# A change to a kernel

A Trainium2 kernel in raw Bass. Each change is traced through the code before it is run; then its result is given, and at the end why.

## The inputs

From the reference program:

~~~python
D_MODEL = 1024
BATCH = 1
SEQ = 256
DEPTH = 2
SSD_HEADS = 16
SSD_HEAD_DIM = 64
SSD_INNER = SSD_HEADS * SSD_HEAD_DIM
SSD_GROUPS = 2
SSD_STATE = 128
SSD_CONV = 4
SSD_CHUNK = 128
SSD_CONV_CH = SSD_INNER + 2 * SSD_GROUPS * SSD_STATE
DT_MIN = 1e-3
DT_MAX = 1e-1
SGU_WIDTH = 1024
SGU_GROUPS = 8
SGU_GROUP_DIM = SGU_WIDTH // SGU_GROUPS
SGU_CHUNK = 128
MLA_HEADS = 16
MLA_Q_RANK = 256
MLA_KV_RANK = 128
MLA_NOPE = 64
MLA_ROPE = 32
MLA_V = 64
MLA_QK = MLA_NOPE + MLA_ROPE
MLA_WIDTH = MLA_HEADS * MLA_V
ATTN_BLOCK = 128
ROPE_BASE = 10000.0
N_BRANCH = 3
IN_SSD = 2 * SSD_INNER + 2 * SSD_GROUPS * SSD_STATE + SSD_HEADS
IN_SGU = 2 * SGU_WIDTH
IN_MLA = MLA_Q_RANK + MLA_KV_RANK + MLA_ROPE
IN_GATE = N_BRANCH * D_MODEL
N_IN = IN_SSD + IN_SGU + IN_MLA + IN_GATE
FFN_DENSE = 2816
N_EXPERTS = 8
TOP_K = 2
FFN_EXPERT = 3584
N_DENSE = (DEPTH + 1) // 2
N_MOE = DEPTH // 2
EPS = 1e-6
LN_EPS = 1e-5
kernel_name = 'hybrid_ssd_sgu_mla_moe_block'
~~~

The reference program's inputs, by name, type and shape:

~~~text
x: float32 [1, 256, 1024]
mix_norm_g: float32 [2, 1024]
w_in: float32 [2, 1024, 8112]
conv_w: float32 [2, 4, 1536]
conv_b: float32 [2, 1536]
dt_bias: float32 [2, 16]
a_log: float32 [2, 16]
d_skip: float32 [2, 16]
ssd_norm_g: float32 [2, 1024]
sgu_ln_g: float32 [2, 1024]
sgu_ln_b: float32 [2, 1024]
sgu_w: float32 [2, 8, 128, 128]
sgu_b: float32 [2, 8, 128]
q_norm_g: float32 [2, 256]
w_uq: float32 [2, 256, 1536]
kv_norm_g: float32 [2, 128]
w_ukv: float32 [2, 128, 2048]
q_head_g: float32 [2, 96]
k_head_g: float32 [2, 96]
w_br_ssd: float32 [2, 1024, 1024]
w_br_sgu: float32 [2, 1024, 1024]
w_br_mla: float32 [2, 1024, 1024]
w_out: float32 [2, 1024, 1024]
ffn_norm_g: float32 [2, 1024]
ffn_w_gate: float32 [1, 1024, 2816]
ffn_w_up: float32 [1, 1024, 2816]
ffn_w_down: float32 [1, 2816, 1024]
router_w: float32 [1, 1024, 8]
moe_w_gate: float32 [1, 8, 1024, 3584]
moe_w_up: float32 [1, 8, 1024, 3584]
moe_w_down: float32 [1, 8, 3584, 1024]
~~~

## The kernel

This version passes the check below. Parts that the changes do not touch are left out, as marked.

~~~python
from contextlib import ExitStack
import concourse.bass as bass
from concourse import mybir
ALU = mybir.AluOpType
ACT = mybir.ActivationFunctionType
F32 = mybir.dt.float32
I32 = mybir.dt.int32
F32R = mybir.dt.float32r
AX = mybir.AxisListType
P = 128
NT = 2
D = 1024
KD = D // P
DEPTH = 2
HEADS = 16
HD = 64
# ... lines 17 to 24 left out
N = 512
# ... lines 26 to 48 left out
def mixer_panels():
# ... lines 50 to 56 left out
    for b, br in enumerate(("ssd", "sgu", "mla")):
        gates = [(f"gate_{br}{n}", "in", C_GATE + D * b + N * n, N) for n in range(2)]
        sums = [(f"br_{br}{n}", br, N * n, N) for n in range(2)]
# ... lines 60 to 62 left out
def psum_jobs():
# ... lines 64 to 74 left out
    j += closing("ssd")
# ... lines 76 to 79 left out
    for kind, i in attention_order():
        if kind != "quarter":
            j += [f"{kind}{i}"]
        elif i[1] == 3:
            j += [f"{i[0]}{t}" for t in range(NT)]
    j += [x for i in BOTH_GATES_FIRST[:4] for x in closing_part("mla", i)]
    j += ["mT00", "mT10"] + closing_part("mla", 4) + ["mT01", "mT11"]
# ... lines 87 to 99 left out
def place_banks():
    bank, turn = {}, 0
    for name in CLAIMS:
        if name[:-1] in PANEL_BANKS:
            bank[name] = PANEL_BANKS[name[:-1]] + int(name[-1])
        elif JOB[name] >= JOB["out00"]:
            bank[name] = (JOB[name] - JOB["out00"]) % 8
        elif name in TURN_BANKS:
            bank[name] = TURN_BANKS[name]
        elif JOB[name] < JOB["kT00"]:
            bank[name] = (JOB[name] + 2) % 8
        elif name.startswith("kT"):
            bank[name] = 2 + (JOB[name] - JOB["kT00"]) % 6
        else:
            bank[name] = 4 + turn % 4
            turn += 1
    return bank
def bank_of(name):
# ... lines 118 to 124 stand in the diff
def closing(br):
    return [x for i in BOTH_GATES_FIRST for x in closing_part(br, i)]
GROUPS = [(0, 4 * q, 4) for q in range(4)] + [(1, 2 * q, 2) for q in range(8)]
QUARTERS = ([("gate_sgu1", 0), ("gate_sgu1", 1)] + [("br_sgu0", r) for r in range(4)] + [("gate_sgu1", 2), ("gate_sgu1", 3)]
            + [("br_sgu1", r) for r in range(4)] + [("gate_mla0", 0), ("gate_mla0", 1)])
def attention_order():
    out = []
    for s in range(len(GROUPS) + 2):
        if s < len(GROUPS):
            out.append(("sc", s))
        out.append(("quarter", QUARTERS[s]))
        if 1 <= s <= len(GROUPS):
# ... lines 137 to 140 left out
def quarters_before():
    out, waiting = {}, ()
    for kind, i in attention_order():
# ... lines 144 to 148 left out
    assert not waiting
# ... lines 150 to 153 left out
assert len(JOB) == len(JOBS)
# ... lines 155 to 159 left out
assert sorted(CLAIMS) == sorted(JOBS)
# ... lines 161 to 171 left out
assert 3 * len(MOE_PANELS) % MOE_RING == 0
ITEM_USES = 3 * len(MOE_PANELS) // MOE_RING
MIXER_HI_SLOTS = 4
# ... lines 175 to 181 left out
def piece_order():
    order, before_job = [], {}
    use_of = {p[0]: use for use, p in enumerate(PANELS)}
    for job in JOBS:
        name, last = job[:-1], job[-1]
# ... lines 187 to 189 left out
        elif job in EARLY_PIECES:
            now = EARLY_PIECES[job]
        elif last == "0" and name in use_of and name not in WHOLE + SPREAD:
# ... lines 193 to 199 left out
assert len(MIXER_PIECES) == len(set(MIXER_PIECES)) == 4 * (len(PANELS) - len(WHOLE))
# ... lines 201 to 203 left out
def pieces_used():
    used, counted = {}, 0
    for c, (use, r) in enumerate(MIXER_PIECES):
# ... lines 207 to 211 left out
        elif name.startswith("xbc"):
# ... lines 213 to 216 left out
USED = pieces_used()
class Split:
    def __init__(self, widths):
        n = len(widths)
        self.widths = widths
        self.order = [("gate", 0), ("up", 0)]
        for i in range(1, n):
            self.order += [("gate", i), ("up", i), ("down", i - 1)]
        self.order += [("down", n - 1)]
        self.at = {x: u for u, x in enumerate(self.order)}
        self.pieces = []
        self.first = []
        for u, (kind, i) in enumerate(self.order):
            self.first.append(len(self.pieces))
            step = D if kind == "down" else KD // 4 * widths[i]
            total = (widths[i] // P if kind == "down" else KD) * (D if kind == "down" else widths[i])
# ... lines 233 to 236 left out
DENSE = Split([w for _, w in DENSE_PANELS])
MOE = Split([w for _, w in MOE_PANELS])
EARLY = 4
STRAIGHT = EXPERTS - 1
BLOCKS_MORE = MAX_ITEMS - EXPERTS
# ... lines 242 to 256 stand in the diff
              "hi_made": len(DENSE.pieces), "lo_made": len(DENSE.pieces)}
DENSE_ADDS.update({name: len(DENSE.widths) for name in ("sg_made", "h_made", "t_full", "hid_hi_made", "hid_made")})
NOTHING = dict.fromkeys(DENSE_ADDS, 0)
CLEARED = dict(NOTHING, hi_made=-EARLY, lo_made=-EARLY)
class Chain:
# ... lines 262 to 268 left out
    def link(self, ins):
        self.mark(ins)
        self.sync()
def hybrid_trunk(nc, A, out):
    with ExitStack() as ctx:
        def sb(name, shape, dt=F32):
            return ctx.enter_context(nc.sbuf_tensor(name, shape, dt))
        x = sb("x", [P, NT, D])
        rows_of = sb("rows_of", [P, EXPERTS, 2], I32)
        hT = sb("hT", [P, KD, NT * P])
        hT_base = nc.sbuf_base - 4 * KD * NT * P
# ... lines 280 to 287 left out
        small = sb("small", [P, 512])
        r_w = sb("r_w", [P, KD, EXPERTS])
# ... lines 290 to 294 left out
        arena_base = nc.sbuf_base - 4 * free
        ps = ctx.enter_context(nc.psum_tensor("ps", [P, 8, N], F32))
        fn_rows = nc.dram_tensor("fn_rows", (NT * P, D), F32, kind="Internal").ap()
        x_rows = nc.dram_tensor("x_rows", ((NT + 1) * P, D), F32, kind="Internal").ap()
        n_pieces = [0]
        def piece(at, *shape):
            n = 1
            for s in shape:
                n *= s
            assert at + n <= free, (at, n, free)
            n_pieces[0] += 1
            v = nc.alloc_sbuf_tensor_at(f"piece{n_pieces[0]}", [P] + list(shape), F32, offset=arena_base + 4 * at)[:]
            return v, at + -(-n // 8) * 8
        slots = [piece(s * SLOT, SLOT)[0] for s in range(MOE_RING)]
        at = RING * SLOT
        at_hT_hi = at
        at += KD * NT * P
        at_conv = at
        kT, _ = piece(at, HEADS, NT * P)
        xin, at = piece(at, 2, 2, NT * P + TAPS - 1)
        xc, at = piece(at, CONV_CHUNKS, NT * P)
        qT, _ = piece(at, HEADS, NT * P)
# ... lines 317 to 324 stand in the diff
        k, at = piece(at, NT, HEADS * QK)
        v, at = piece(at, NT, HEADS, HD)
        prob, _ = piece(at, 2, N)
        probT, _ = piece(at + 2 * N, 2, N)
        lat, _ = piece(at, NT, LAT_DT)
        sgu_wT, _ = piece(at, 8, P)
        mt, at = piece(at, 4, N)
        xn, _ = piece(at, NT, D)
        u, at = piece(at, NT, D)
        vs, at = piece(at, NT, D)
        sgu_raw, _ = piece(at, 8, P)
        cbm, _ = piece(at + 8 * P, 4, P)
        at_yT = at
        yT, at = piece(at, KD, NT * P)
        latT, _ = piece(at, 3, NT * P)
        b_tok, _ = piece(at + 3 * NT * P, 2, P)
        gate, at = piece(at, NT, N)
        prev, _ = piece(at, 2, N)
        xd, _ = piece(at + 2 * N, D)
        merged, at = piece(at, NT, D)
        at_mixer_hi = at
        assert at + MIXER_HI_SLOTS * D <= free
        at = MOE_RING * SLOT
        fn, at = piece(at, NT, D)
        at_sg = at
        sg, at = piece(at, NT, N)
        at_h = at
        h, at = piece(at, NT, N)
        at_xg = at
        xg, at = piece(at, KD, P)
        at_y = at
        rows_, at = piece(at, D)
        pick, at = piece(at, NT, P)
        wpick, at = piece(at, NT, P)
        at_place = at
        at += NT * P
        items, at = piece(at, 8, ITEM_SLOTS * EXPERTS)
        pos_item, at = piece(at, NT, ITEM_SLOTS)
        route, at = piece(at, 12, NT, EXPERTS)
        def over(name, base, at, shape):
            return nc.alloc_sbuf_tensor_at(name, [P] + shape, F32R, offset=base + 4 * at)
        w_lo = [over(f"w_lo{s}", arena_base, s * SLOT, [SLOT]) for s in range(MOE_RING)]
        w_item = items[:, 7, 0:NT * (ITEM_SLOTS + 1)].rearrange("p (t i) -> p t i", t=NT)
        at += NT * ITEM_SLOTS
        y_hi = over("y_hi", arena_base, at_y, [D])
        y_lo = [over("y_lo0", arena_base, at_sg + N, [N]), over("y_lo1", arena_base, at_h + N, [N])]
        place_T = over("place_T", arena_base, at_place, [NT, P])
        xg_lo = over("xg_lo", arena_base, at_xg, [KD, P])
        hT_lo = over("hT_lo", hT_base, 0, [KD, NT * P])
        hT_hi = over("hT_hi", arena_base, at_hT_hi, [KD, NT * P])
        mixer_hi = over("mixer_hi", arena_base, at_mixer_hi, [MIXER_HI_SLOTS, D])
# ... lines 376 to 381 stand in the diff
        xg_hi = over("xg_hi", arena_base, at, [KD, P])
        at += KD * P
        w_hi = over("w_hi", arena_base, at, [HI_SLOTS, D])
        at += HI_SLOTS * D
        found_by, at = piece(at, EXPERTS, NT, 3)
        assert at <= free
        s_at = [0]
        def tiny(n):
            s_at[0] += n
            assert s_at[0] <= 512
            return small[:, s_at[0] - n:s_at[0]]
        def by(ap, **kw):
            (n1, s1), = [(a, b) for a, b in kw.items()]
            return ap.rearrange(f"p (a {n1}) -> p a {n1}", **{n1: s1})
# ... lines 396 to 414 left out
        rsum = by(tiny(32), h=HEADS)
        rinv = by(tiny(32), h=HEADS)
# ... lines 417 to 432 left out
        before = cst("before", P)
# ... lines 434 to 439 left out
        def spread(ap, n):
            return ap.unsqueeze(2).to_broadcast([ap.shape[0], ap.shape[1], n])
# ... lines 442 to 471 left out
        small_in = local("small_in")
        dt_in = local("dt_in")
        S = {name: local(name) for name in (
            "squared", "mean_made", "rooted", "normed", "conv_made", "silu_made", "dt_neg", "dt_log", "a_exp",
            "adt_made", "tail_made", "cs_exp", "xs_made", "xd_made", "decay_made", "mt_made", "y_made", "ysq_made",
# ... lines 477 to 483 stand in the diff
            "first_tile_made", "mean_inverted", "second_normed", "picked", "w_picked", "y_hi_made", "gathered", "xg_made", "xg_hi_made", "xg_lo_made", "wpickT_full", "wpickT_made",
            "y_copied", "scattered", "added", "dt_exp", "table_made", "indexed", "slots_made",
            "logits", "chosen", "ranks", "gap_made", "gap_exp")}
        assert numbers == list(range(numbers[0], numbers[0] + len(numbers)))
        cleared = range(numbers[0], numbers[-1] + 1)
# ... lines 489 to 491 left out
        def passed(eng, name, n):
            L = layer[id(eng)]
            eng.wait_ge(S[name], L * EACH_LAYER[name] + n)
# ... lines 495 to 503 left out
        def piece_free(eng, c):
            if c >= MIXER_HI_SLOTS:
                what, n = USED[c - MIXER_HI_SLOTS]
                if what == "job":
# ... lines 508 to 510 left out
        def mixer_piece(c):
# ... lines 512 to 514 left out
            def cut(ap):
                ap = ap[:, 0:KD * width].rearrange("p (k n) -> p k n", k=KD)
                return ap[:, :, r * P:(r + 1) * P] if name.startswith("xbc") else ap[:, 2 * r:2 * r + 2, :]
            kc, n = (KD, P) if name.startswith("xbc") else (2, width)
            hi = mixer_hi[:, c % MIXER_HI_SLOTS, 0:kc * n].rearrange("p (k n) -> p k n", k=kc)
            return sl, cut(slots[sl]), hi, cut(w_lo[sl])
        def take(eng, name):
            keep_ahead(eng, name)
            job_done(eng, name)
            return ps[:, bank_of(name)]
        def give(name, ins):
            ins.then_inc(bank_free[bank_of(name)], 1)
        def given(eng, name):
            keep_ahead(eng, name)
            b = bank_of(name)
            L = layer[id(eng)]
            eng.wait_ge(bank_free[b], L * bank_uses[b] + BANK_USE[name] + 1)
# ... lines 532 to 540 left out
        def hidden_in(i, tiles):
            return slice(0, 2) if tiles == 2 else slice(i % 2, i % 2 + 1)
# ... lines 543 to 559 left out
        def halves(name):
            return sorted(((t, hh) for t in range(NT) for hh in range(2)), key=lambda x: JOB[f"{name}{x[0]}{x[1]}"])
# ... lines 562 to 578 left out
        def _(sp):
# ... lines 580 to 645 left out
            for e in range(EXPERTS):
                for u in range(len(MOE.order)):
                    s, n = moe_slot(u), u // MOE_RING
                    if e == 0 and n == 0 and s in SLOT_FREE_AFTER:
                        sp.wait_ge(bank_full, (DEPTH - 1) * len(JOBS) + JOB[SLOT_FREE_AFTER[s]] + 1)
# ... lines 651 to 668 left out
        def _(pool):
# ... lines 670 to 672 left out
            pool.memset(small[:], 0.0).then_inc(setup_done, 1)
# ... lines 674 to 708 left out
        def _(pe):
# ... lines 710 to 735 left out
                    last = pe.transpose(b[0:m, at:at + n], a, ident[0:n, 0:n])
                    at += n
                done(last)
            def htile(kk, t):
                return hT[:, kk, t * P:(t + 1) * P]
# ... lines 741 to 746 stand in the diff
                panels_past, pieces_past = past * len(split.order), past * len(split.pieces)
                hidden_past = past * n_panels
                def turn_hidden(i):
                    pe.wait_ge(S["h_made"], before["h_made"] + hidden_past + i + 1)
                    for t in range(tiles):
# ... lines 752 to 754 left out
                for c, (u, at_, n, ends) in enumerate(split.pieces):
                    kind, i = split.order[u]
                    s, width = slot_of(u), split.widths[i]
                    if turn_late and kind == "gate" and i == 1 and at_ == 0:
# ... lines 759 to 766 left out
                    for t in range(tiles):
                        if kind == "down":
                            j = at_ // D
                            a_hi, a_lo = (a[:, hidden_in(i, tiles), :][:, t, j * P:(j + 1) * P] for a in (hid_hi, hid_lo))
                            for half in range(2):
                                cs_ = slice(half * N, (half + 1) * N)
# ... lines 773 to 778 left out
                        else:
                            b = ps[:, (0 if kind == "gate" else 2) + t, 0:width]
                            for j in range(n // width):
                                kk = at_ // width + j
                                a_hi, a_lo = lhs(kk, t)
                                cs_ = slice(j * width, (j + 1) * width)
                                pe.matmul(b, a_hi, hi[:, cs_], start=(kk == 0), stop=False)
                                pe.matmul(b, a_hi, lo[:, cs_], start=False, stop=False)
                                last = pe.matmul(b, a_lo, hi[:, cs_], start=False, stop=(kk == KD - 1))
# ... lines 788 to 790 left out
                    if turn_late and kind == "gate" and i == 1 and at_ == 0:
# ... lines 792 to 808 left out
            for L in range(DEPTH):
# ... lines 810 to 812 left out
                def panel(name):
                    assert PANELS[use[0]][0] == name, (PANELS[use[0]], name)
# ... lines 815 to 819 left out
                    return s, slot_view(s, chunks_of.get(src, KD), width), width
# ... lines 821 to 826 left out
                def project(name, lhs, upto=4, between=None):
                    s, _, width = panel(name)
                    banks = [bank(f"{name}{t}") for t in range(NT)]
                    def quarters(first, end):
                        for r in range(first, end):
                            hi, lo = split_piece()
                            for t in range(NT):
                                b = banks[t][:, 0:width]
                                for j in range(2):
                                    kk = 2 * r + j
                                    a_hi, a_lo = lhs(kk, t)
                                    pe.matmul(b, a_hi, hi[:, j, :], start=(kk == 0), stop=False)
                                    pe.matmul(b, a_hi, lo[:, j, :], start=False, stop=False)
                                    last = pe.matmul(b, a_lo, hi[:, j, :], start=False, stop=(kk == KD - 1))
                                if r == 3:
                                    done(last)
                            if r < 3:
                                last.then_inc(S["mixer_piece_used"], 1)
                            if r == 0:
                                release()
                            if between:
                                between(r)
                        if end == 4:
                            unreleased.append((s, bank_full, L * len(JOBS) + JOB[f"{name}1"] + 1))
                    quarters(0, upto)
                    return quarters
                def close_part(br, i, y, ready, between=None):
                    if i == 1:
                        for t in range(NT):
                            ready(t)
                            for hh in range(2):
                                turn_over(f"yT_{br}{t}{hh}",
                                          [y[:, t, c * P:(c + 1) * P] for c in range(4 * hh, 4 * hh + 4)])
                        return
                    what, n = (("gate", 0), None, ("br", 0), ("gate", 1), ("br", 1))[i]
# ... lines 862 to 871 stand in the diff
                    for t in range(NT):
                        turn_over(f"mT{t}{hh}", [merged[:, t, c * P:(c + 1) * P] for c in range(4 * hh, 4 * hh + 4)])
                def merged_split(hh):
                    for t in range(NT):
                        given(pe, f"mT{t}{hh}")
# ... lines 877 to 884 left out
                if L:
                    stay_awake(16, yT_hi[:].rearrange("p k n -> p (k n)"), bank_of("xbc0"))
                passed(pe, "h_lo_made", 4)
                for n in range(3):
                    s, _, _ = panel(f"xbc{n}")
                    for i in range(2):
                        b = bank(f"xbc{2 * n + i}")
                        for j in range(2):
                            hi, lo = split_piece()
                            o_ = b[:, j * NT * P:(j + 1) * NT * P]
                            for kk in range(KD):
                                pe.matmul(o_, hi[:, kk, :], hT_hi[:, kk, :], start=(kk == 0), stop=False)
                                pe.matmul(o_, lo[:, kk, :], hT_hi[:, kk, :], start=False, stop=False)
                                last = pe.matmul(o_, hi[:, kk, :], hT_lo[:, kk, :], start=False, stop=(kk == KD - 1))
# ... lines 899 to 903 left out
                project("lat", hsplit)
                project("u0", hsplit)
# ... lines 906 to 974 left out
                project("z0", hsplit)
                project("z1", hsplit)
                for i in range(2):
                    turn_over(f"wt{i}", [sgu_raw[:, g, :] for g in range(4 * i, 4 * i + 4)])
                for what, row in (("lng", "ln_g"), ("lnb", "ln_b")):
                    for hh in range(2):
                        b = bank(f"{what}{hh}")
# ... lines 982 to 988 left out
                for i in BOTH_GATES_FIRST:
                    close_part("ssd", i, xh, lambda t: passed(pe, "y_normed", t + 1))
                def turn_heads(w_no, name, src):
                    for t in range(NT):
                        passed(pe, "hnorm_made", t + 1 if w_no == 0 else 3)
# ... lines 994 to 1002 left out
                for t in range(NT):
                    passed(pe, "v_normed", t + 1)
# ... lines 1005 to 1011 left out
                rest_of = {"gate_sgu0": project("gate_sgu0", hsplit, 2)}
                turn_heads(1, "kT", k)
                rest_of["gate_sgu0"](2, 3)
                close_part("sgu", 1, u, u_ready)
# ... lines 1016 to 1018 left out
                for kind, i in attention_order():
                    if kind == "quarter":
# ... lines 1021 to 1027 left out
                        else:
                            rest_of[name] = project(name, hsplit if name.startswith("gate") else ysplit, 1)
                        continue
                    t, h0, nh = GROUPS[i]
                    blocks = t + 1
                    b = bank(f"{kind}{i}")
                    if kind == "sc":
                        keys = blocks * P
                        for j in range(nh):
# ... lines 1037 to 1056 stand in the diff
                turn_merged(1)
                out1 = project("out1", hsplit, 2)
                merged_split(1)
                out0(2, 4)
                release()
# ... lines 1062 to 1070 left out
                if L < 1:
# ... lines 1072 to 1077 left out
                    ffn(DENSE, NT, dense_slot, hsplit, lambda t, half: ps[:, 4 + 2 * t + half], NOTHING,
                        in_first=second_half)
                    release()
            for hh in range(2):
# ... lines 1082 to 1085 left out
                for t in range(NT):
                    for kk in range(4 * hh, 4 * hh + 4):
                        last = pe.matmul(ps[:, 3 * t, 0:EXPERTS], htile(kk, t), r_w[:, kk, :],
                                         start=(kk == 0), stop=(kk == KD - 1))
# ... lines 1090 to 1100 left out
            def gather(picks):
                pe.wait_ge(S["picked"], picks)
                for c in range(KD):
# ... lines 1104 to 1183 left out
        def _(act):
            def copy_out(name, out_ap, in_ap):
                give(name, act.activation(out_ap, in_ap, ACT.Copy))
            def lead(hi, s, at_, n):
                act.activation(hi, slots[s][:, at_:at_ + n], ACT.Copy).then_inc(S["hi_made"], 1)
            def ffn(split, tiles, slot_of, wait_full, before, at_end=None, early=0, past=0, scale=None):
# ... lines 1190 to 1197 left out
                for i, width in enumerate(split.widths):
                    ahead(split.through("gate", i) + AHEAD)
                    wait_panel(act, split, "gate", i, past, before)
# ... lines 1201 to 1218 left out
            for L in range(DEPTH):
                layer[id(act)] = L
                leads = [0]
                def lead_mixer(upto):
                    while leads[0] < min(upto, len(MIXER_PIECES)):
# ... lines 1224 to 1232 left out
                        act.activation(hi, value, ACT.Copy).then_inc(S["mixer_hi_made"], 1)
# ... lines 1234 to 1242 left out
                act.activation(xn[:, 1, :], x[:, 1, :], ACT.Copy, scale=rs[:, 1:2]).then_inc(S["second_normed"], 1)
# ... lines 1244 to 1246 left out
                for t in range(NT):
                    for hh in range(2):
                        given(act, f"ht{t}{hh}")
                        cut = (slice(None), slice(4 * hh, 4 * hh + 4), slice(t * P, (t + 1) * P))
                        act.activation(hT_hi[cut], hT[cut], ACT.Copy).then_inc(S["h_hi_made"], 1)
# ... lines 1252 to 1269 left out
                act.activation(dte, dtv, ACT.Exp).then_inc(S["dt_exp"], 1)
# ... lines 1271 to 1337 left out
                passed(act, "var_made", 1)
                act.activation(lrs, lss, ACT.Sqrt).then_inc(S["vroot_made"], 1)
                passed(act, "hmean_made", 1)
                act.activation(ssh, ssh, ACT.Sqrt).then_inc(S["hroot_made"], 1)
                passed(act, "y_scale_made", 1)
                for t in range(NT):
                    for g in range(2):
                        cut = xh[:, t, g * N:(g + 1) * N]
                        ins = act.activation(cut, cut, ACT.Copy, scale=rsg[:, t, g:g + 1])
# ... lines 1347 to 1349 left out
                def gate_panel(br, n):
# ... lines 1351 to 1353 left out
                    gates.append(f"{br}{n}")
                    for t in range(NT):
                        b = take(act, f"gate_{br}{n}{t}")
                        give(f"gate_{br}{n}{t}", act.activation(gate[:, t, :], b, ACT.Sigmoid))
                gate_panel("ssd", 0)
                for t in range(NT):
                    for hh in range(2):
                        given(act, f"yT_ssd{t}{hh}")
                        cut = (slice(None), slice(4 * hh, 4 * hh + 4), slice(t * P, (t + 1) * P))
                        act.activation(ssd_hi[cut], yT[cut], ACT.Copy).then_inc(S["yT_hi_made"], 1)
                gate_panel("ssd", 1)
                for name, dst in (("qT", qT), ("kT", kT)):
                    for t in range(NT):
                        for i in range(4):
                            b = take(act, f"{name}{t}{i}")
                            if dst is kT and t == 0 and i == 0:
                                passed(act, "hnorm_made", 3)
                            to = dst[0:QK, 4 * i:4 * i + 4, t * P:(t + 1) * P]
                            if dst is qT:
                                give(f"{name}{t}{i}", act.activation(to, by(b[0:QK, :], h=P), ACT.Copy,
# ... lines 1374 to 1376 left out
                def turned(name, dst, pairs):
                    for t, hh in pairs:
                        b = take(act, f"{name}{t}{hh}")
                        act.activation(dst[:, 4 * hh:4 * hh + 4, t * P:(t + 1) * P], by(b, h=P), ACT.Copy
                                       ).then_inc(S["yT_hi_made"], 1)
                turned("yT_sgu", yT_hi, halves("yT_sgu"))
                gate_panel("sgu", 0)
                for kind, i in attention_order():
                    if kind == "sc":
                        t, h0, nh = GROUPS[i]
                        keys = (t + 1) * P
                        lead_mixer(quarter_end(i) + MIXER_AHEAD)
                        passed(act, "max_made", i + 1)
                        for j in range(nh):
                            p_ = prob[:, i % 2, j * keys:(j + 1) * keys]
                            e_ = act.activation(p_, p_, ACT.Exp, bias=nmx[:, i % 2, j:j + 1],
                                                scale=q_scale[:, t, h0 + j:h0 + j + 1],
                                                accum_out=rsum[:, t, h0 + j:h0 + j + 1])
                        e_.then_inc(S["prob_made"], 1)
                    elif kind == "pt":
                        b = take(act, f"pt{i}")
# ... lines 1398 to 1407 stand in the diff
                def square_sums():
                    for t in range(NT):
                        given(act, f"out1{t}")
                        act.activation(fn[:, t, :], x[:, t, :], ACT.Square, accum_out=fss[:, t:t + 1]
                                       ).then_inc(S["fsquared"], 1)
                if L < 1:
                    def dense_full(u):
                        act.wait_ge(ring_full[dense_slot(u)], 16 * ((len(PANELS) + u) // RING + 1))
                    def split_half(hh):
                        for t in range(NT):
                            given(act, f"ft{t}{hh}")
                            cut = (slice(None), slice(4 * hh, 4 * hh + 4), slice(t * P, (t + 1) * P))
                            act.activation(hT_hi[cut], hT[cut], ACT.Copy).then_inc(S["hT_hi_made"], 1)
# ... lines 1421 to 1433 left out
                    passed(act, "fmean_made", 1)
                    act.activation(frs, fss, ACT.Sqrt).then_inc(S["frooted"], 1)
                    job_done(act, "out11")
# ... lines 1437 to 1455 left out
            passed(act, "fmean_made", 1)
            act.activation(frs, fss, ACT.Sqrt).then_inc(S["frooted"], 1)
            passed(act, "frs_made", 1)
            for t in range(NT):
                act.activation(fn[:, t, :], x[:, t, :], ACT.Copy, scale=frs[:, t:t + 1]).then_inc(S["fn_made"], 1)
            def lead_tokens(made):
                act.wait_ge(S["xg_made"], made)
                act.activation(xg_hi[:], xg, ACT.Copy).then_inc(S["xg_hi_made"], 1)
            def place(turned, scattered):
                act.wait_ge(S["wpickT_full"], turned)
                if scattered:
                    act.wait_ge(S["scattered"], scattered)
                act.activation(place_T[:], by(ps[:, 3, 0:NT * P], h=P), ACT.Copy).then_inc(S["wpickT_made"], 1)
# ... lines 1469 to 1519 left out
        def _(dve):
# ... lines 1521 to 1530 left out
            def ffn(split, tiles, slot_of, before, after=None, tokens=None, early=0, past=0, scale=None, first_ahead=AHEAD):
# ... lines 1532 to 1537 left out
                for i, width in enumerate(split.widths):
# ... lines 1539 to 1543 left out
                    if scale is None:
                        ins = dve.tensor_tensor(h[:, 0:tiles, 0:width], ps[:, 2:2 + tiles, 0:width], sg[:, 0:tiles, 0:width],
                                                ALU.mult)
                    else:
                        for t in range(tiles):
                            ins = dve.scalar_tensor_tensor(h[:, t, 0:width], ps[:, 2 + t, 0:width], scale[:, t:t + 1],
# ... lines 1550 to 1556 left out
                    dve.tensor_tensor(hid_lo[:, hidden_in(i, tiles), 0:width], ps[:, 2:2 + tiles, 0:width],
                                      hid_hi[:, hidden_in(i, tiles), 0:width].bitcast(F32), ALU.subtract).then_inc(S["hid_made"], 1)
# ... lines 1559 to 1566 left out
            for L in range(DEPTH):
                layer[id(dve)] = L
                rests = [0]
                def rest_mixer(upto):
                    while rests[0] < min(upto, len(MIXER_PIECES)):
# ... lines 1572 to 1575 left out
                        dve.tensor_tensor(lo, value, hi.bitcast(F32), ALU.subtract).then_inc(S["mixer_lo_made"], 1)
# ... lines 1577 to 1585 left out
                dve.reciprocal(rs[:], rs[:]).then_inc(S["mean_inverted"], 1)
# ... lines 1587 to 1594 left out
                for t in range(NT):
                    for hh in range(2):
                        cut = (slice(None), slice(4 * hh, 4 * hh + 4), slice(t * P, (t + 1) * P))
# ... lines 1598 to 1602 left out
                for i in range(6):
                    given(dve, f"xbc{i}")
                    for tap in range(TAPS):
                        for j in range(2):
# ... lines 1607 to 1611 left out
                            else:
                                ins = dve.scalar_tensor_tensor(xc[:, c, :], src, w, xc[:, c, :], ALU.mult, ALU.add)
# ... lines 1614 to 1666 left out
                dve.tensor_tensor(decay, csv[:, 2, :], csv[:, 0, :], ALU.subtract).then_inc(S["tail_made"], 1)
# ... lines 1668 to 1684 left out
                def turn_query(t):
# ... lines 1686 to 1694 left out
                    dve.tensor_tensor(x2, r[:, 2], r[:, 3], ALU.add).then_inc(S["hnorm_made"], 1)
# ... lines 1696 to 1703 left out
                for g in range(2):
                    given(dve, f"yo{g}")
                    cut = xh[:, 1, g * N:(g + 1) * N]
                    mark(dve.tensor_tensor(cut, cut, xd[:, g * N:(g + 1) * N], ALU.add))
                given(dve, "cb")
                for c in range(NT):
# ... lines 1710 to 1726 left out
                    for g in range(2):
                        cut = xh[:, c, g * N:(g + 1) * N]
# ... lines 1729 to 1739 left out
                for n in range(2):
                    for t in range(NT):
                        cut = xh[:, t, n * N:(n + 1) * N]
                        given(dve, f"yd{t}{n}")
                        given(dve, f"z{n}{t}")
                        dve.tensor_tensor(cut, cut, gate[:, t, :], ALU.mult).then_inc(S["y_made"], 1)
# ... lines 1746 to 1758 left out
                dve.tensor_scalar(by(lss, h=1), mv[:, :, 1:2], LN_EPS, None, ALU.add).then_inc(S["var_made"], 1)
                passed(dve, "yroot_made", 1)
                dve.reciprocal(rsg, rsg).then_inc(S["y_scale_made"], 1)
# ... lines 1762 to 1767 left out
                for what, op in (("lng", ALU.mult), ("lnb", ALU.add)):
                    rest_mixer(NEEDED["gate_ssd01"])
                    for hh in range(2):
                        b = take(dve, f"{what}{hh}")
                        for t in range(NT):
                            if what == "lnb":
                                given(dve, f"lng{hh}")
                            cut = vs[:, t, hh * N:(hh + 1) * N]
                            ins = dve.tensor_tensor(cut, b, cut, op)
# ... lines 1777 to 1783 left out
                dve.tensor_copy(small[:, 510:511], mv[:, 0, 0:1]).then_inc(S["v_normed"], 2)
                for t in range(NT):
                    for hh in range(2):
                        b = take(dve, f"yT_ssd{t}{hh}")
                        give(f"yT_ssd{t}{hh}", dve.tensor_tensor(yT[:, 4 * hh:4 * hh + 4, t * P:(t + 1) * P], by(b, h=P),
                                                                 spread(col("ssd", 4 * hh, 4), P), ALU.mult))
                for t in range(NT):
                    for hh in range(2):
                        cut = (slice(None), slice(4 * hh, 4 * hh + 4), slice(t * P, (t + 1) * P))
                        passed(dve, "yT_hi_made", 2 * t + hh + 1)
                        dve.tensor_tensor(yT_lo[cut], yT[cut], ssd_hi[cut].bitcast(F32), ALU.subtract
                                          ).then_inc(S["yT_lo_made"], 1)
                turned_so_far = [4]
                def turned(name, dst_hi, dst_lo, pairs):
                    for t, hh in pairs:
                        cut = (slice(None), slice(4 * hh, 4 * hh + 4), slice(t * P, (t + 1) * P))
                        b = take(dve, f"{name}{t}{hh}")
                        turned_so_far[0] += 1
                        passed(dve, "yT_hi_made", turned_so_far[0])
                        give(f"{name}{t}{hh}", dve.tensor_tensor(dst_lo[cut], by(b, h=P), dst_hi[cut].bitcast(F32),
                                                                 ALU.subtract))
                def merge(br, n, tiles=range(NT)):
                    for t in tiles:
                        b = take(dve, f"br_{br}{n}{t}")
                        given(dve, f"gate_{br}{n}{t}")
                        cut = merged[:, t, n * N:(n + 1) * N]
                        if br == "ssd":
                            give(f"br_{br}{n}{t}", dve.tensor_tensor(cut, b, gate[:, t, :], ALU.mult))
                            given(dve, f"br_{br}{n}{t}")
                            dve.tensor_copy(small[:, 509:510], small[:, 510:511]).then_inc(S["gated"], 1)
                        else:
                            give(f"br_{br}{n}{t}", dve.tensor_tensor(gate[:, t, :], b, gate[:, t, :], ALU.mult))
                            given(dve, f"br_{br}{n}{t}")
                            dve.tensor_tensor(cut, cut, gate[:, t, :], ALU.add).then_inc(S["gated"], 1)
                def turn_keys():
                    passed(dve, "hroot_made", 1)
                    link(dve.reciprocal(ssh, ssh))
# ... lines 1821 to 1823 left out
                    mark(dve.tensor_tensor(a[:, :, 0:NOPE], a[:, :, 0:NOPE], spread(k_scale, NOPE), ALU.mult))
                    rest_mixer(norm_pieces(1))
                    for t in range(NT):
                        ins = dve.tensor_tensor(by(k[:, t, :], h=QK)[:, :, NOPE:], repeat(key_pe[:, 1, t, :], HEADS),
                                                spread(k_scale[:, t * HEADS:(t + 1) * HEADS], 2 * HALF_ROPE), ALU.mult)
                        if t == 0:
                            link(ins)
                    ins.then_inc(S["hnorm_made"], 1)
                    rest_mixer(norm_pieces(2))
                turn_keys()
                merge("ssd", 0)
                keep_ahead(dve, "gate_ssd11")
                merge("ssd", 1)
                for t in range(NT):
                    for n in range(2):
                        given(dve, f"u{n}{t}")
                    for hh in range(2):
                        b = take(dve, f"mx{t}{hh}")
                        for i in range(4):
                            g = 4 * hh + i
                            cut = u[:, t, g * P:(g + 1) * P]
                            ins = dve.scalar_tensor_tensor(cut, b[:, i * P:(i + 1) * P], col("sgu_b", g), cut,
                                                           ALU.add, ALU.mult)
                            if i == 3:
# ... lines 1848 to 1853 stand in the diff
                            merge("sgu", n, (1,))
                        second_merge.clear()
                        if i[0].startswith("br") and i[1] == 3:
                            merge("sgu", int(i[0][-1]), (0,))
# ... lines 1858 to 1867 stand in the diff
                        pr = by(prob[:, i % 2, :], h=keys)
                        give(f"sc{i}", dve.tensor_tensor(pr, by(b, h=keys), repeat(mask[:, 2 * P - keys:], nh), ALU.add))
                        given(dve, f"sc{i}")
                        link(dve.tensor_reduce(mx[:, 0:nh], pr, AX.X, ALU.max))
                        if i >= 2:
                            passed(dve, "prob_made", i - 1)
                        dve.scalar_tensor_tensor(nmx[:, i % 2, 0:nh], mx[:, 0:nh], -1.0, q_scale[:, t, h0:h0 + nh],
                                                 ALU.mult, ALU.mult).then_inc(S["max_made"], 1)
# ... lines 1876 to 1889 stand in the diff
                turned("mT", hT_hi, hT_lo, halves("mT")[2:])
                keep_ahead(dve, "out10")
                def add_out(n):
                    for t in range(NT):
                        b = take(dve, f"out{n}{t}")
                        cut = x[:, t, n * N:(n + 1) * N]
                        give(f"out{n}{t}", dve.tensor_tensor(cut, b, cut, ALU.add))
                def turned_x(hh):
                    for t in range(NT):
                        b = take(dve, f"ft{t}{hh}")
                        give(f"ft{t}{hh}", dve.tensor_tensor(hT[:, 4 * hh:4 * hh + 4, t * P:(t + 1) * P], by(b, h=P),
                                                             spread(col("ffn", 4 * hh, 4), P), ALU.mult))
                def split_half(hh):
                    for t in range(NT):
                        cut = (slice(None), slice(4 * hh, 4 * hh + 4), slice(t * P, (t + 1) * P))
                        dve.wait_ge(S["hT_hi_made"], 2 * hh + t + 1)
                        dve.tensor_tensor(hT_lo[cut], hT[cut], hT_hi[cut].bitcast(F32), ALU.subtract
# ... lines 1907 to 1911 left out
                if L < 1:
# ... lines 1913 to 1922 left out
                    passed(dve, "fsquared", 2)
                    root_mean(fss, D, EPS, S["fmean_made"])
                    passed(dve, "frooted", 1)
                    dve.reciprocal(frs, frs).then_inc(S["frs_made"], 1)
# ... lines 1927 to 1929 left out
                    for t in range(NT):
                        if t:
                            dve.wait_ge(S["panel_done"], len(DENSE.order))
                        for half in range(2):
                            cut = x[:, t, half * N:(half + 1) * N]
                            dve.tensor_tensor(cut, ps[:, 4 + 2 * t + half], cut, ALU.add).then_inc(x_made, 1)
# ... lines 1936 to 1945 left out
            passed(dve, "fsquared", 2)
            root_mean(fss, D, EPS, S["fmean_made"])
            passed(dve, "frooted", 1)
            dve.reciprocal(frs, frs).then_inc(S["frs_made"], 1)
# ... lines 1950 to 1992 left out
            def rest_of_tokens(hi_made):
                dve.wait_ge(S["xg_hi_made"], hi_made)
                dve.tensor_tensor(xg_lo[:], xg, xg_hi[:].bitcast(F32), ALU.subtract).then_inc(S["xg_lo_made"], 1)
            def rest_of_y(hi_made):
                for half in range(2):
                    dve.wait_ge(S["y_hi_made"], hi_made + half + 1)
                    dve.tensor_tensor(y_lo[half][:], ps[:, 4 + half], y_hi[:, half * N:(half + 1) * N].bitcast(F32),
                                      ALU.subtract).then_inc(S["y_copied"], 1)
            def add_outputs(signal, scattered, weight, halves_signal=(1,)):
                for j in range(4):
                    half, t = j // 2, j % 2
                    dve.wait_ge(S["scattered"], scattered + j + 1)
                    cut = x[:, t, half * N:(half + 1) * N]
                    ins = dve.scalar_tensor_tensor(cut, ps[:, SCATTER_BANKS[j]], weight[t], cut, ALU.mult, ALU.add)
# ... lines 2007 to 2035 left out
            def number_tokens():
# ... lines 2037 to 2048 left out
                dve.tensor_copy(small[:, 509:510], small[:, 510:511]).then_inc(S["table_made"], 1)
# ... lines 2050 to 2060 left out
            for hh in range(2):
                dve.wait_ge(S["xg_hi_made"], hh + 1)
                dve.tensor_tensor(xg_lo[:, 4 * hh:4 * hh + 4, :], xg[:, 4 * hh:4 * hh + 4, :],
                                  xg_hi[:, 4 * hh:4 * hh + 4, :].bitcast(F32), ALU.subtract).then_inc(S["xg_lo_made"], 1)
# ... lines 2065 to 2164 left out
~~~

## The check

Each version is built for the chip and then run in the instruction-level simulator with its race detector on. The run must end, and the outputs must be finite and agree with the reference within bounds. A version can fail by a data race, a semaphore race, a deadlock, NaN or inf, wrong values, a read of memory that it has not written, or a refusal by the build. The simulator fills memory that was never written with NaN and refuses most reads of bytes that still belong to an earlier tile.

## Change 1, to the kernel above

~~~diff
--- before.py
+++ after.py
@@ -118,7 +118,7 @@
     return BANK[name]
 def closing_part(br, i):
     if i == 1:
-        return [f"yT_{br}{t}{h}" for t in range(NT) for h in range(2)]
+        return [f"yT_{br}{t}{h}" for t in range(NT) for h in range(2)] if br != "mla" else []
     what, n = (("gate", 0), None, ("br", 0), ("gate", 1), ("br", 1))[i]
     return [f"{what}_{br}{n}{t}" for t in range(NT)]
 BOTH_GATES_FIRST = (0, 1, 3, 2, 4)
@@ -242,15 +242,15 @@
 assert len(MOE.pieces) % HI_SLOTS == 0 and EARLY <= MOE.first[1]
 SCATTER_BANKS = (6, 7, 1, 3)
 MOE_SLOTS = (4, 5, 6, 2, 0, 1, 3)
-SLOT_FREE_AFTER = {4: "yT_mla11", 5: "yT_mla11", 6: "br_mla11", 3: "out11"}
+SLOT_FREE_AFTER = {4: "gate_mla11", 5: "br_mla11", 6: "br_mla11", 3: "out11"}
 EACH_LAYER = {
     "squared": 2, "mean_made": 1, "rooted": 1, "normed": 1, "mean_inverted": 1, "second_normed": 1, "conv_made": 6, "silu_made": 6, "dt_neg": 1, "dt_log": 1,
     "a_exp": 1, "adt_made": 1, "tail_made": 1, "cs_exp": 2, "xs_made": 2, "xd_made": 1, "decay_made": 8, "mt_made": 8,
     "y_made": 4, "ysq_made": 4, "ymean_made": 1, "yroot_made": 1, "y_normed": 2, "y_scale_made": 1, "latsq_made": 2,
     "latmean_made": 1, "latroot_made": 1, "lat_normed": 2, "kv_copied": 8, "gated": 12, "hsq_made": 4, "hmean_made": 1,
-    "hroot_made": 1, "hnorm_made": 3, "max_made": 12, "prob_made": 12, "o_made": 12, "var_made": 1, "vroot_made": 1,
+    "hroot_made": 1, "hnorm_made": 3, "max_made": 12, "prob_made": 12, "prob_normed": 12, "o_hi_made": 12, "var_made": 1, "vroot_made": 1,
     "v_normed": 2, "fsquared": 2, "fmean_made": 1, "frooted": 1, "frs_made": 1, "h_hi_made": 4, "h_lo_made": 4,
-    "yT_hi_made": 16, "yT_lo_made": 4, "dt_exp": 1,
+    "yT_hi_made": 12, "yT_lo_made": 4, "dt_exp": 1,
     "mixer_hi_made": len(MIXER_PIECES), "mixer_lo_made": len(MIXER_PIECES),
     "mixer_piece_used": sum(what == "piece" for what, _ in USED.values())}
 DENSE_ADDS = {"panel_done": len(DENSE.order), "piece_used": len(DENSE.pieces) - len(DENSE.order),
@@ -317,8 +317,8 @@
         xh, at = piece(at, NT, D)
         tmp, _ = piece(at_conv + KD * NT * P, HEADS * QK)
         key_sq, _ = piece(at_conv + KD * NT * P, NT * HEADS * NOPE)
+        at_xs = at
         xs, at = piece(at, NT, D)
-        o, _ = piece(at, NT, D)
         q, at = piece(at, NT, HEADS * QK)
         at += 48
         at_k = at
@@ -376,6 +376,11 @@
         yT_lo = over("yT_lo", arena_base, at_yT, [KD, NT * P])
         ssd_hi = over("ssd_hi", arena_base, at_conv, [KD, NT * P])
         yT_hi = over("yT_hi", arena_base, at_k, [KD, NT * P])
+        at_o = at_k - 2 * KD * NT * P
+        at_o_hi, at_o_lo = at_k - 5 * D, at_o + KD * NT * P - (at_o + KD * NT * P - at_yT) % 64
+        o_hi = over("o_hi", arena_base, at_o_hi, [KD, NT * P])
+        o_lo = over("o_lo", arena_base, at_o_lo, [KD, NT * P])
+        assert at_o_hi >= at_xs and at_o_hi + KD * NT * P <= at_o_lo <= at_k - KD * NT * P
         hid_hi = over("hid_hi", arena_base, at, [NT, N])
         hid_lo = over("hid_lo", arena_base, at + NT * N, [NT, N])
         at += 2 * NT * N
@@ -477,7 +482,7 @@
             "ymean_made", "yroot_made", "y_normed", "y_scale_made",
             "latsq_made", "latmean_made", "latroot_made", "lat_normed",
             "kv_copied", "gated", "hsq_made", "hmean_made", "hroot_made", "hnorm_made", "max_made",
-            "prob_made", "o_made", "var_made", "vroot_made", "v_normed", "fsquared", "fmean_made",
+            "prob_made", "prob_normed", "o_hi_made", "var_made", "vroot_made", "v_normed", "fsquared", "fmean_made",
             "frooted", "frs_made", "fn_made", "sg_made", "h_made", "t_full", "hid_hi_made", "hid_made",
             "mixer_hi_made", "mixer_lo_made", "mixer_piece_used", "h_hi_made", "h_lo_made",
             "yT_hi_made", "yT_lo_made", "hi_made", "lo_made", "piece_used", "panel_done", "hT_hi_made", "hT_lo_made",
@@ -741,6 +746,7 @@
             def both(a_hi, a_lo):
                 return lambda kk, t: (a_hi[:, kk, t * P:(t + 1) * P], a_lo[:, kk, t * P:(t + 1) * P])
             hsplit, ssplit, ysplit = both(hT_hi, hT_lo), both(ssd_hi, yT_lo), both(yT_hi, yT_lo)
+            osplit = both(o_hi, o_lo)
             def ffn(split, tiles, slot_of, lhs, acc, before, before_turn=None, before_down=None, past=0, in_first=None,
                     turn_late=True):
                 n_panels = len(split.widths)
@@ -862,10 +868,9 @@
                     if i == 2 and br == "ssd":
                         passed(pe, "yT_lo_made", 4)
                     elif i == 2:
-                        for t in range(NT):
-                            for hh in range(2):
-                                given(pe, f"yT_{br}{t}{hh}")
-                    project(f"{what}_{br}{n}", hsplit if what == "gate" else ssplit if br == "ssd" else ysplit,
+                        for g in range(len(GROUPS)):
+                            given(pe, f"o{g}")
+                    project(f"{what}_{br}{n}", hsplit if what == "gate" else ssplit if br == "ssd" else osplit,
                             between=between)
                 def turn_merged(hh):
                     passed(pe, "gated", 10 + 2 * hh)
@@ -1037,20 +1042,21 @@
                             last = pe.matmul(b[:, j * keys:(j + 1) * keys], qT[0:QK, h0 + j, t * P:(t + 1) * P],
                                              kT[0:QK, h0 + j, 0:keys], start=True, stop=True)
                     elif kind == "pt":
-                        passed(pe, "prob_made", i + 1)
+                        passed(pe, "prob_normed", i + 1)
                         for j in range(4):
                             last = pe.transpose(b[:, j * P:(j + 1) * P], prob[:, i % 2, j * P:(j + 1) * P], ident)
                     else:
                         given(pe, f"pt{i}")
-                        for j in range(nh):
+                        for j in range(0, nh, 2):
                             for kb in range(blocks):
-                                at = (j * blocks + kb) * P
-                                last = pe.matmul(b[:, j * HD:(j + 1) * HD], probT[:, i % 2, at:at + P],
-                                                 v[:, kb, h0 + j, :], start=(kb == 0), stop=(kb == blocks - 1))
+                                for e in range(2):
+                                    at = ((j + e) * blocks + kb) * P
+                                    last = pe.matmul(b[HD * e:HD * (e + 1), j // 2 * P:(j // 2 + 1) * P], v[:, kb, h0 + j + e, :],
+                                                     probT[:, i % 2, at:at + P], start=(kb == 0), stop=(kb == blocks - 1))
                     done(last)
                 rest_of["gate_mla0"](2, 4)
-                for i in BOTH_GATES_FIRST[1:]:
-                    close_part("mla", i, o, lambda t: passed(pe, "o_made", (4, 12)[t]),
+                for i in BOTH_GATES_FIRST[2:]:
+                    close_part("mla", i, None, None,
                                (lambda r: turn_merged(0) if r == 1 else None) if i == 4 else None)
                 merged_split(0)
                 out0 = project("out0", hsplit, 2)
@@ -1398,10 +1404,14 @@
                         if i >= 2:
                             job_done(act, f"o{i - 2}")
                         copy_out(f"pt{i}", probT[:, i % 2, :], b)
+                    elif kind == "o":
+                        t, h0, nh = GROUPS[i]
+                        b = take(act, f"o{i}")
+                        act.activation(o_hi[:, h0 // 2:(h0 + nh) // 2, t * P:(t + 1) * P], by(b[:, 0:nh * HD], h=P), ACT.Copy
+                                       ).then_inc(S["o_hi_made"], 1)
                     elif i == ("gate_sgu1", 3):
                         gate_panel("sgu", 1)
                 gate_panel("mla", 0)
-                turned("yT_mla", yT_hi, halves("yT_mla"))
                 gate_panel("mla", 1)
                 turned("mT", hT_hi, halves("mT"))
                 keep_ahead(act, "out10")
@@ -1848,6 +1858,13 @@
                                 give(f"mx{t}{hh}", ins)
                 turned("yT_sgu", yT_hi, yT_lo, halves("yT_sgu"))
                 second_merge = []
+                def norm_prob(i):
+                    t, h0, nh = GROUPS[i]
+                    keys = (t + 1) * P
+                    passed(dve, "prob_made", i + 1)
+                    link(dve.reciprocal(rinv[:, t, h0:h0 + nh], rsum[:, t, h0:h0 + nh]))
+                    pr = by(prob[:, i % 2, :], h=keys)
+                    dve.tensor_tensor(pr, pr, spread(rinv[:, t, h0:h0 + nh], keys), ALU.mult).then_inc(S["prob_normed"], 1)
                 for kind, i in attention_order():
                     if kind == "quarter":
                         for n in second_merge:
@@ -1858,10 +1875,14 @@
                             second_merge.append(int(i[0][-1]))
                         continue
                     if kind == "pt":
+                        if i == len(GROUPS) - 1:
+                            norm_prob(i)
                         continue
                     t, h0, nh = GROUPS[i]
                     keys = (t + 1) * P
                     if kind == "sc":
+                        if i:
+                            norm_prob(i - 1)
                         b = take(dve, f"sc{i}")
                         if i >= 2:
                             job_done(dve, f"pt{i - 2}")
@@ -1876,14 +1897,10 @@
                         rest_mixer(quarter_end(i) + MIXER_AHEAD)
                         passed(dve, "max_made", i + 1)
                     else:
-                        passed(dve, "prob_made", i + 1)
-                        link(dve.reciprocal(rinv[:, t, h0:h0 + nh], rsum[:, t, h0:h0 + nh]))
+                        cut = (slice(None), slice(h0 // 2, (h0 + nh) // 2), slice(t * P, (t + 1) * P))
                         b = take(dve, f"o{i}")
-                        give(f"o{i}", dve.tensor_tensor(by(o[:, t, h0 * HD:(h0 + nh) * HD], h=HD), by(b[:, 0:nh * HD], h=HD),
-                                                        spread(rinv[:, t, h0:h0 + nh], HD), ALU.mult))
-                        given(dve, f"o{i}")
-                        dve.tensor_copy(small[:, 509:510], small[:, 510:511]).then_inc(S["o_made"], 1)
-                turned("yT_mla", yT_hi, yT_lo, halves("yT_mla"))
+                        passed(dve, "o_hi_made", i + 1)
+                        give(f"o{i}", dve.tensor_tensor(o_lo[cut], by(b[:, 0:nh * HD], h=P), o_hi[cut].bitcast(F32), ALU.subtract))
                 merge("mla", 0)
                 turned("mT", hT_hi, hT_lo, halves("mT")[:2])
                 merge("mla", 1)
~~~

### Trace

1. The diff in order.
- `closing_part` drops the four `yT_mla` jobs.
- `SLOT_FREE_AFTER` retargets slots 4 and 5.
- `EACH_LAYER`: `o_made` becomes `prob_normed` 12 and `o_hi_made` 12; `yT_hi_made` goes from 16 to 12.
- Arena: the `o` piece goes; `at_xs` is recorded; `o_hi` and `o_lo` are F32R overlays [8, 256].
- Names: the semaphore list matches the two new names.
- PE: `osplit` is added; `br_mla` waits for all 12 `o{g}` banks; `pt` waits for `prob_normed`; `o` is computed transposed, two heads stacked on 128 partitions; `close_part` starts from index 2.
- ACT: the PSUM copy `o{i}` to `o_hi` is added; `turned("yT_mla")` is removed.
- DVE: `norm_prob` is added, `o_lo` is made as PSUM minus `o_hi`, and the old normalisation and turn are removed.

2. Job lists. `BOTH_GATES_FIRST` is (0, 1, 3, 2, 4). PE now closes mla with (3, 2, 4): gate1, br0, br1. Index 1 gives an empty list, so the jobs agree. `yT_hi_made`: 4 from ssd, 4 from sgu, 4 from mT, making 12, as declared. DVE's `turned_so_far` starts at 4, reaches 8 after sgu and 12 after mT. The counts close.

3. The new pipeline: can it deadlock? At DVE's `sc` with i=0 there is no norm. At i=1, `norm_prob(0)` waits for `prob_made` 1. ACT makes that after `max_made` 1, which DVE incremented at sc0. At i=11 it is `norm_prob(10)`, waiting for 11; the last, `norm_prob(11)`, runs at `pt` 11. PE's pt0 waits for `prob_normed` 1, which precedes `take(dve, "sc1")` on DVE and needs only ACT. For o0, ACT waits for the PE job, then DVE waits for `o_hi_made` 1; neither needs a later step of DVE. The part of `attention_order` after `if 1 <= s` is left out, but `len(GROUPS) + 2` rounds fit pt at lag 1 and o at lag 2. No cycle shows.

4. `prob` reuse. The in-place multiply follows `prob_made`, so the exponentials and `rsum` have landed. `link` stands between the reciprocal and its use. The next writer of that half, sc i, waits for `job_done(dve, "pt{i-2}")`. Closed.

5. The `o` matmuls. For nh=4, blocks=1: j=0 and 2, e=0 and 1; the output is `b[64e:64e+64, (j//2)*128 : +128]`, stationary `v[:, kb, h]` of 64 columns, moving `probT` of 128 columns. The two e groups are open together when blocks=2, in one bank. The Trainium skill's PSUM page says `first_mm` clears the bank only on the quadrants written, so e=0 (quadrants 0, 1) and e=1 (2, 3) are independent. For nh=4 the second pair starts when the first has finished, so cleared bits do no harm. The column start at 0 or 64 is legal.

6. Bank sharing. ACT reads the bank first; DVE reads it after `passed(dve, "o_hi_made", i + 1)`, and only DVE gives the bank. The two reads are ordered, and each SBUF output has one writer.

7. Arena addresses, taken relative to X = `at_xs`, in words. `qT, _ = piece(at, HEADS, NT * P)` and then `xh, at = piece(at, NT, D)` start at the same place, because the first discards its end. xh has 2048 words, so both start at X-2048. qT has 16 × 256 = 4096 words and covers X-2048 to X+2048, which is xh and all of xs. q starts at X+2048 and has 2 × 1536 = 3072 words, to X+5120; plus 48 gives `at_k` = X+5168.
- `at_o_hi` = X+5168-5120 = X+48, ending at X+2096.
- `at_o` = X+1072; plus 2048 is X+3120. X+3120 to `at_yT` is k 3072, v 2048, mt 2048, u 2048, vs 2048, plus 2048 up to `at_k`: 13312 = 208 × 64, so nothing is subtracted. `at_o_lo` = X+3120, ending at X+5168.
The assert holds: X+48 >= X, X+2096 <= X+3120 <= X+3120. The build goes on.

8. `o_lo` lies in q and its 48 words of padding; q has been turned into qT by then. That one closes. `o_hi` lies on X+48 to X+2096, and qT reaches X+2048. Is qT dead when `o_hi` is written? qT head h starts at X+256(h-8), so `o_hi` covers head 8 from query 48 on, through head 15.

9. Trip o0: t=0, h0=0, nh=4. ACT writes `o_hi[:, 0:2, 0:128]`: X+48 to X+176 and X+304 to X+432. In qT these are queries 48 to 175 of heads 8 and 9. sc2 (t=0, heads 8 to 11) reads queries 0 to 127, and the order places sc2 before o0 on PE, where matmuls complete in order; it is unharmed. But group 8 is (1, 8, 2): sc8 reads `qT[0:QK, 8 + j, 128:256]`. Queries 128 to 175 of heads 8 and 9 now hold attention output.

10. Middle trip o4: t=1, h0=0, nh=2, writing `o_hi[:, 0:1, 128:256]`, X+176 to X+304: queries 176 to 255 of head 8 and 0 to 47 of head 9. It falls at round 6, sc8 at round 8. So all 128 second-tile queries of head 8 are gone before sc8. o1, o2 and o3 do the same to queries 128 to 175 of heads 10 to 15, before sc9, sc10 and sc11. The last trip, o11, comes after every score and harms nothing.

11. Is this overwrite a race? ACT's o0 write increments `o_hi_made`; DVE waits for it before `o_lo`, and DVE later increments `prob_normed`, for which PE waits at a `pt` before sc8. For o4: DVE's o4 at round 6, then `norm_prob(6)` at round 7, then PE's pt6, then sc8. These two writes are ordered before the read, so the read takes the wrong bytes every time. They are initialised and finite.

12. Could qT have been copied or its reads moved? The `sc` matmul still reads `qT[0:QK, h0 + j, ...]`, and ACT writes qT only before attention. Nothing rebuilds it.

13. Remaining places. The old `o` sat at X+2048, just past qT, which is why it was safe. RING and SLOT are left out, so the slot releases cannot be added up exactly. `br_mla` waits on `given(pe, "o{g}")` for all 12, so `o_lo` and `o_hi` are complete before its reads.

14. Weighing. The certain fault is `o_hi` over heads 8 to 15 of qT while their second-tile scores are still to come. It is finite, and passes the layout assert. Scores of token tile 1 for half the heads would be formed from wrong queries, altering softmax and the layer output well beyond rounding. Wrong values are forecast; a race report is the less likely alternative.

Verdict before the run: it gives wrong values (chance of passing: 6 in 100).

### Result

The version read memory that it had not written, or went out of bounds.

~~~text
RuntimeError: Attempt to read data for sbuf tensor piece11_59 (id: 33) accessed memory that's potentially conflicting with
  - o_hi_112 (line 365, 
~~~

## Trying a fix

Steps 7 to 11 found it. `piece11` is `qT`, the fourth piece after seven slots; the other party is `o_hi`. The message is cut there. A repair must supply 2048 dead words: `u`, already transposed, leaves `qT`, `yT_hi` and `o_lo` in place; q cannot hold both halves.

~~~diff
--- before.py
+++ after.py
@@ -378,8 +378,8 @@
         yT_hi = over("yT_hi", arena_base, at_k, [KD, NT * P])
         at_o = at_k - 2 * KD * NT * P
-        at_o_hi, at_o_lo = at_k - 5 * D, at_o + KD * NT * P - (at_o + KD * NT * P - at_yT) % 64
+        at_o_hi, at_o_lo = at_yT - 2 * NT * D, at_o + KD * NT * P - (at_o + KD * NT * P - at_yT) % 64
         o_hi = over("o_hi", arena_base, at_o_hi, [KD, NT * P])
         o_lo = over("o_lo", arena_base, at_o_lo, [KD, NT * P])
-        assert at_o_hi >= at_xs and at_o_hi + KD * NT * P <= at_o_lo <= at_k - KD * NT * P
+        assert at_xs + NT * D <= at_o_lo <= at_k - KD * NT * P and at_o_hi + KD * NT * P == at_yT - NT * D
         hid_hi = over("hid_hi", arena_base, at, [NT, N])
         hid_lo = over("hid_lo", arena_base, at + NT * N, [NT, N])
~~~

`o_hi` covers exactly `u`, which ends `NT * D` words below `at_yT`. The `yT_sgu` transposes read `u` before `o0` on PE, and ACT waits for `o0` before it writes. `o_lo` stays in q, past `qT`, and the new assert demands that. No space is added. The risk is a left-out use of `u` or `xn` during attention, or a fault in the transposed output that the first one hid; both look less likely than a pass. Chance of passing: 85 in 100.

The patched version passed the check.

The pass confirms that with `o_hi` on `u` no read is refused and the outputs agree; it does not show how a chip behaves, as the patched version was not run there. The patch cures the overlap: `qT` keeps its words until the last score. The last 48 words of `o_lo` lie in the padding after `q`, not in `q` itself. It adds no wait and gives up no part of the change. The halves could trade places, `o_hi` in q from `at_k - 3 * D` and `o_lo` on `u`; that was not run.

## Why change 1 failed

The deciding rule is the check's own: it refuses most reads of bytes that still belong to an earlier tile. The message shows that this also covers a read under the old name of bytes that a later tensor has taken. That the refused read is the one for score group 8 is likely; the message names tensors, not instructions.

Before the change the old `o` began where `qT` ends. The new assert's lower bound for `o_hi` was `at_xs`, 2048 words short of that end. By the code, a chip would compute scores from overwritten queries (not run).

The trace in hindsight. Steps 7 to 10 and 12 hold on recount.

Step 11 is right that the `o0` and `o4` writes are ordered before the read. Its "so the read takes the wrong bytes every time" fits a chip by the code, but is false of the check, which refuses the read; that the bytes are initialised and finite is true, but it does not let the read through. It assumed that a written, ordered byte may be read under any tensor's name, though `qT` and `o_hi` are separate allocations over the same words. Step 14 then ranked wrong values first and named a race as the alternative, never weighing the refusal. The `sc` read of `qT` after the write to `o_hi`, set against the stated check, gave the outcome before any run: execution stops at the read, so no output is compared.

No second fault was named, and the patched version showed none.

To carry over. When a change overlays a new tensor on an arena, compare its range with the whole range of every tensor still to be read there, including one whose `piece` call discards its end, as `qT` does. If a late read under the old name follows a write under the new one, expect this simulator, which refuses most such reads, to stop there before wrong values can be compared.
